# A change to a kernel

A Trainium2 kernel in Tile. Each change is traced through the code before it is run; then its result is given, and at the end why.

## The inputs

From the reference program:

~~~python
D_MODEL = 1024
BATCH = 1
SEQ = 512
DEPTH = 2
GRID_W = 64
CHUNK = 128
EPS = 1e-6
MIX_WIDTH = D_MODEL
RET_HEADS = 8
RET_DH = (MIX_WIDTH // 2) // RET_HEADS
RET_WIDTH = RET_HEADS * RET_DH
ROPE_BASE = 10000.0
NA_HEADS = 8
NA_DH = (MIX_WIDTH // 2) // NA_HEADS
NA_WIDTH = NA_HEADS * NA_DH
NA_WIN_R = 8
NA_WIN_C = 16
NA_QBLK = 16
AB_IN_DIM = 4 * RET_WIDTH + 3 * NA_WIDTH
SSD_INNER = 2 * D_MODEL
SSD_HEADDIM = 64
SSD_HEADS = SSD_INNER // SSD_HEADDIM
SSD_GROUPS = 4
SSD_HPG = SSD_HEADS // SSD_GROUPS
SSD_STATE = 128
SSD_CONV = 5
SSD_XBC = SSD_INNER + 2 * SSD_GROUPS * SSD_STATE
SSD_IN_DIM = SSD_INNER + SSD_XBC + 2 * SSD_HEADS
FFN_DIM = 2816
FFN_CONV = 3
N_EVEN = (DEPTH + 1) // 2
N_ODD = DEPTH // 2
kernel_name = 'hybrid_retention_natten_ssd_encoder'
~~~

The reference program's inputs, by name, type and shape:

~~~text
x: float32 [1, 512, 1024]
norm_mix_pre: float32 [2, 1024]
norm_mix_post: float32 [2, 1024]
norm_ffn_pre: float32 [2, 1024]
norm_ffn_post: float32 [2, 1024]
ab_w_in: float32 [1, 1024, 3584]
ab_ret_decay_logit: float32 [1, 2, 8]
ab_ret_gn_g: float32 [1, 512]
ab_na_rpb: float32 [1, 8, 15, 31]
ab_w_out: float32 [1, 1024, 1024]
c_w_in: float32 [1, 1024, 5184]
c_conv_w: float32 [1, 5, 3072]
c_conv_b: float32 [1, 3072]
c_dt_bias: float32 [1, 2, 32]
c_a_log: float32 [1, 2, 32]
c_d_skip: float32 [1, 32]
c_norm_g: float32 [1, 2048]
c_w_out: float32 [1, 2048, 1024]
ffn_w_up: float32 [2, 1024, 5632]
ffn_conv_w: float32 [2, 3, 5632]
ffn_conv_b: float32 [2, 5632]
ffn_w_down: float32 [2, 2816, 1024]
~~~

## The kernel

This version passes the check below.

~~~python
from contextlib import ExitStack
import concourse.bass as bass
import concourse.tile as tile
from concourse import mybir
from concourse.masks import make_identity
F32 = mybir.dt.float32
R32 = mybir.dt.float32r
BF16 = mybir.dt.bfloat16
AF = mybir.ActivationFunctionType
ALU = mybir.AluOpType
PSUM = bass.MemoryType.PSUM
DRAM = bass.MemoryType.DRAM
P = 128
S = 512
NT = S // P
D = 1024
KD = D // P
EPS = 1e-6
FFN = 2816
NF = FFN // P
class Env:
    def __init__(self, ctx, tc):
        self.tc, self.nc = tc, tc.nc
        nc = self.nc
        pool = lambda name, bufs, **kw: ctx.enter_context(tc.tile_pool(name=name, bufs=bufs, **kw))
        self.const = pool("const", 1)
        self.res = pool("res", 1)
        self.wst = pool("wst", 3)
        self.whi = pool("whi", 4)
        self.wlo = pool("wlo", 4)
        self.gain = pool("gain", 2)
        self.tmp = pool("tmp", 7)
        self.small = pool("small", 6)
        pool("pad", 1).tile([P, 32], F32, name="pad")
        self.mm = pool("mm", 4, space=PSUM)
        self.px = pool("px", 4, space=PSUM)
        self.dram = pool("dram", 1, space=DRAM)
        head = self.const.tile([P, 96 + P], F32, name="head")
        self.ident, self.mhalf = head[:, 96:], head[:, 0:1]
        make_identity(nc, self.ident)
        nc.vector.memset(self.mhalf, -0.5)
        self.x = self.res.tile([P, NT, D], F32, name="x")
        self.xh = self.res.tile([P, KD, S], R32, name="xh")
        self.xl = self.res.tile([P, KD, S], R32, name="xl")
        self.late, self.xs = [], {}
    def wunit(self, src, parts=None):
        nc = self.nc
        st = self.wst.tile([P, 1024], F32, name="wst")
        nc.sync.dma_start(st, src)
        halves = slice(0, 512), slice(512, 1024)
        if parts is None:
            hi, lo = self.whi.tile([P, 1024], R32, name="whi"), self.wlo.tile([P, 1024], R32, name="wlo")
            with self.tc.high_priority(60):
                self.split(hi, lo, st)
            return [(hi[:, c], lo[:, c]) for c in halves]
        with self.tc.high_priority(60):
            for j, c in enumerate(halves):
                self.split(parts[j], parts[j + 2], st[:, c])
        return [(parts[j], parts[j + 2]) for j in range(2)]
    def bcast(self, row):
        g = self.gain.tile([P, D], F32, name="gain")
        self.nc.sync.dma_start(g, row.partition_broadcast(P))
        return g
    def split(self, hi, lo, src):
        self.nc.scalar.copy(hi, src)
        self.nc.vector.tensor_tensor(lo, src, hi.bitcast(F32), op=ALU.subtract)
    def mm3(self, out, lh, ll, rh, rl, first, last):
        mm = self.nc.tensor.matmul
        mm(out, lh, rh, start=first, stop=False)
        mm(out, ll, rh, start=False, stop=False)
        mm(out, lh, rl, start=False, stop=last)
    def together(self, products, inputs):
        for m in products:
            for i in inputs:
                self.tc.add_manual_dep(m.ins, i.ins.name, mybir.DependencyInfo(
                    mybir.DependencyClass.Sync, mybir.DependencyReason.DATA))
    def proj_fm(self, out, w, c0=0, c1=S):
        for k in range(KD):
            hi, lo = w[k // 4]
            c = slice(k % 4 * P, k % 4 * P + P)
            self.mm3(out[:, c0:c1], hi[:, c], lo[:, c],
                     self.xh[:, k, c0:c1], self.xl[:, k, c0:c1], k == 0, k == KD - 1)
    def inv_rms(self, name, a, b=None):
        nc = self.nc
        v = self.small.tile([P, 1], F32, name="v_" + name)
        nc.vector.tensor_scalar(v, a, EPS, b, op0=ALU.add, **({"op1": ALU.add} if b is not None else {}))
        r = self.small.tile([P, 1], F32, name="r_" + name)
        nc.gpsimd.tensor_tensor(r, v, self.mhalf, op=ALU.pow)
        return r
    def sumsq(self, src, n, name):
        s = self.small.tile([P, 1], F32, name=name)
        w = src.shape[-1]
        junk = self.tmp.tile([P, w], BF16, name="junk", tag="tmp")
        self.nc.scalar.activation(junk, src, AF.Square, scale=float(n) ** -0.5, accum_out=s)
        return s
    def norm(self, t, g_pre):
        nc = self.nc
        ss = self.sumsq(self.x[:, t, :], D, "ssx")
        r = self.inv_rms("x", ss)
        self.xs[t] = []
        for h in range(2):
            c = slice(h * 512, (h + 1) * 512)
            xs = self.tmp.tile([P, 512], F32, name="xs", tag="tmp")
            nc.vector.scalar_tensor_tensor(xs, self.x[:, t, c], r, g_pre[:, c], op0=ALU.mult, op1=ALU.mult)
            self.xs[t].append(xs)
    def turn(self, t):
        nc = self.nc
        for h, xs in enumerate(self.xs[t]):
            pt = self.px.tile([P, 4, P], F32, name="pt", tag="px")
            for j in range(4):
                nc.tensor.transpose(pt[:, j], xs[:, j * P:(j + 1) * P], self.ident)
            o = (slice(None), slice(h * 4, h * 4 + 4), slice(t * P, (t + 1) * P))
            self.split(self.xh[o], self.xl[o], pt)
    def post_half(self, st, t, n, ps, g_post, eng=None, m=None):
        nc = self.nc
        s = self.sumsq(ps, D, f"ssm{n}")
        if m is None:
            m = self.tmp.tile([P, 512], F32, name="mg", tag="tmp")
        (eng or nc.vector).tensor_tensor(m, ps, g_post[:, n * 512:(n + 1) * 512], op=ALU.mult)
        st.setdefault(t, []).append((s, m))
    def finish(self, steps, st, done):
        for step in steps.split():
            t = int(step[1])
            if step[0] == "x":
                self.post_norm(st, t)
            elif step[0] == "s":
                done(t)
            elif t in self.xs:
                self.turn(t)
    def flush(self):
        if self.late:
            self.late.pop(0)()
    def post_norm(self, st, t):
        nc = self.nc
        (s0, m0), (s1, m1) = st[t]
        r = self.inv_rms("m", s0, s1)
        for h, m in enumerate((m0, m1)):
            xs = self.x[:, t, h * 512:(h + 1) * 512]
            nc.vector.scalar_tensor_tensor(xs, m, r, xs, op0=ALU.mult, op1=ALU.add)
DOWN = ("x0 s0", "x1 s1 t0", "x2 s2 t1", "x3 s3")
LATE = ("t2", "t3")
def down_tm(E, batches, w_dram, act, g_post, done, extra):
    st, ps = {}, {}
    nk = w_dram.shape[1] * 2
    k0 = [0, 0]
    for b, parts in enumerate(batches):
        last = b == len(batches) - 1
        ws = [(n, k0[n] + 2 * i, w_dram[n, k0[n] // 2 + i]) for n, u in parts for i in range(u)]
        ws = [(n, k, E.wunit(w, extra(i) if last else None)) for i, (n, k, w) in enumerate(ws)]
        for n, u in parts:
            k0[n] += 2 * u
        for t in range(NT):
            tt = slice(t * P, (t + 1) * P)
            for n, k1, w in ws:
                if k1 == 0:
                    late = len(ps) >= NT and last and len(parts) > 1 and t == 0
                    ps[n, t] = (E.px if late else E.mm).tile([P, 512], F32, name="mm", tag="px" if late else "mm")
                for i in range(2):
                    ah, al = act(k1 + i)
                    E.mm3(ps[n, t], ah[:, tt], al[:, tt], *w[i], k1 + i == 0, k1 + i == nk - 1)
                if k1 + 2 == nk:
                    E.post_half(st, t, n, ps[n, t], g_post)
            if last:
                E.finish(DOWN[t], st, done)
    E.late += [lambda s=s: E.finish(s, st, done) for s in LATE]
def ffn(E, w_up, cw, w_down, g_post_row, done):
    nc, tc = E.nc, E.tc
    with ExitStack() as ctx:
        hp = ctx.enter_context(tc.tile_pool(name="ffn_h", bufs=NF))
        cp = ctx.enter_context(tc.tile_pool(name="ffn_c", bufs=1))
        cwt = cp.tile([P, 2, NF, 4], F32, name="cwt")
        nc.sync.dma_start(cwt, cw)
        hs = []
        def conv(ps, s, f):
            w = lambda i: cwt[:, s, f, i:i + 1]
            o = E.tmp.tile([P, S], F32, name=f"cv{s}", tag="tmp")
            nc.scalar.activation(o, ps, AF.Identity, scale=w(1), bias=w(3))
            nc.vector.scalar_tensor_tensor(o[:, 1:], ps[:, :S - 1], w(0), o[:, 1:], op0=ALU.mult, op1=ALU.add)
            nc.vector.scalar_tensor_tensor(o[:, :S - 1], ps[:, 1:], w(2), o[:, :S - 1], op0=ALU.mult, op1=ALU.add)
            return o
        def tail(f, pg, pv):
            g = conv(pg, 0, f)
            nc.scalar.activation(g, g, AF.Gelu_apprx_tanh)
            v = conv(pv, 1, f)
            nc.vector.tensor_tensor(v, g, v, op=ALU.mult)
            h = (hp.tile([P, S], R32, name="hh"), hp.tile([P, S], R32, name="hl"))
            E.split(*h, v)
            hs.append(h)
        extra = lambda i=0: [hp.tile([P, S], R32, name=n) for n in ("hh", "hh", "hl", "hl")]
        w0 = [[E.wunit(w_up[s, f], extra() if 2 * f + s >= 2 else None) for s in range(2)] for f in range(2)]
        p0 = [[E.mm.tile([P, S], F32, name="mm") for s in range(2)] for f in range(2)]
        for c in range(2):
            for i in range(4):
                f, s = i // 2, i % 2
                E.proj_fm(p0[f][s], w0[f][s], c * 256, c * 256 + 256)
                if c == 0 and i in (1, 2):
                    E.flush()
        for f in range(2):
            tail(f, *p0[f])
        for f in range(2, NF):
            ps = []
            for s in range(2):
                w = E.wunit(w_up[s, f])
                ps.append(E.mm.tile([P, S], F32, name="mm"))
                E.proj_fm(ps[-1], w)
            tail(f, *ps)
        g_post = E.bcast(g_post_row)
        batches = [[(0, u)] for u in (2, 2, 2, 2, 2, 1)] + [[(1, u)] for u in (2, 2, 1, 6)]
        down_tm(E, batches, w_down, lambda k: hs[k], g_post, done, lambda i: extra() if i not in (2, 3) else None)
def log1p_exp_neg(E, alloc, z):
    nc = E.nc
    e, s, q, r = (alloc(n) for n in "esqr")
    nc.vector.scalar_tensor_tensor(e, z, -1.0, z, op0=ALU.mult, op1=ALU.min)
    nc.scalar.activation(e, e, AF.Exp)
    nc.vector.tensor_scalar(s, e, 2.0, None, op0=ALU.add)
    nc.vector.reciprocal(s, s)
    nc.vector.tensor_tensor(s, s, e, op=ALU.mult)
    nc.vector.tensor_tensor(q, s, s, op=ALU.mult)
    nc.vector.tensor_scalar(r, q, 2.0 / 15, 2.0 / 13, op0=ALU.mult, op1=ALU.add)
    for c in (11, 9, 7, 5, 3, 1):
        nc.vector.tensor_tensor(r, r, q, op=ALU.mult)
        nc.vector.tensor_scalar(r, r, 2.0 / c, None, op0=ALU.add)
    nc.vector.tensor_tensor(r, r, s, op=ALU.mult)
    return r
NPAIR = 4
TOEP = S + 3 * P
NA_PAIRS = ((0, 1), (2, 3), (1, 2), (3, 4), (5, 6), (4, 5), (6, 7))
NA_BLK = ((0, 0, 1), (1, 2, 3), (3, 3, 4), (4, 5, 6))
NA_KIND = (0, 1, 1, 2)
OUT_ORDER = (1, 0, 6, 4, 5, 2, 3, 7)
PAIRS = (
    "nq rq rk nk rg d s1 s0 a0 a1 v0 w0 s3 s2 a2 a3 v2 w1 w2 n w3 o",
    "rq rk nk nq rg d s1 s0 a0 a1 v0 s3 w0 s2 a2 a3 v2 w1 w2 w3 o n",
    "rq rk nk nq rg d s1 s0 a0 a1 v0 w0 s2 a2 s3 a3 w1 w2 v2 n w3 o",
    "rq rk rg nk nq d s1 s0 s2 a0 a1 v0 a2 a3 s3 v2 w1 w2 w0 n w3 o",
)
def mixer0(E, w0, w_v, w_fm, tabs, dist_d, logit, gn, bias, w_out, g_post_row, done):
    nc, tc = E.nc, E.tc
    with ExitStack() as ctx:
        pool = lambda name, bufs: ctx.enter_context(tc.tile_pool(name=name, bufs=bufs))
        one, two, sd, bp = pool("m0", 1), pool("m0b", 2), pool("m0s", 7), pool("m0n", 2)
        rot = one.tile([P, 2, S], F32, name="rot")
        nc.sync.dma_start(rot, tabs)
        dist = one.tile([P, TOEP], F32, name="dist")
        nc.sync.dma_start(dist, dist_d)
        bones = one.tile([P, P], F32, name="bones")
        nc.vector.memset(bones, 0.0)
        for h in range(2):
            nc.vector.memset(bones[h * 64:h * 64 + 64, h * 64:h * 64 + 64], 1.0 / 64)
        zg = one.tile([P, 48], F32, name="zg")
        z, gnt = zg[:, :16], zg[:, 16:16 + NPAIR]
        nc.sync.dma_start(z, logit.partition_broadcast(P))
        nc.sync.dma_start(gnt, gn)
        lp = log1p_exp_neg(E, lambda n: one.tile([P, 16], F32, name="lp_" + n), z)
        lg = one.tile([P, 2, 8], F32, name="lg")
        lgv = lg.rearrange("p a b -> p (a b)")
        nc.vector.scalar_tensor_tensor(lgv, z, 0.0, lp, op0=ALU.min, op1=ALU.subtract)
        nc.vector.tensor_scalar(lg[:, 1], lg[:, 1], -1.0, None, op0=ALU.mult)
        rv = one.tile([P, NT, 512], F32, name="rv")
        nvd = E.dram.tile([8, 64, 512], F32, name="nvd")
        for s in range(2):
            ps = [E.mm.tile([P, 512], F32, name="mm") for _ in range(NT)]
            for u in range(4):
                w = w0.pop(0) if w0 else E.wunit(w_v[s, u])
                for t in range(NT):
                    tt = slice(t * P, (t + 1) * P)
                    for i in range(2):
                        k = 2 * u + i
                        E.mm3(ps[t], E.xh[:, k, tt], E.xl[:, k, tt], *w[i], k == 0, k == KD - 1)
            for t in range(NT):
                if s == 0:
                    pv = ps[t].rearrange("p (h d) -> p h d", h=8)
                    mu = E.small.tile([P, 8], F32, name="mu")
                    nc.vector.tensor_reduce(mu, pv, axis=mybir.AxisListType.X, op=ALU.add)
                    nc.vector.scalar_tensor_tensor(
                        rv[:, t].rearrange("p (h d) -> p h d", h=8),
                        mu.rearrange("p (h o) -> p h o", o=1).broadcast_to([P, 8, 64]), -1.0 / 64, pv,
                        op0=ALU.mult, op1=ALU.add)
                else:
                    nv = E.tmp.tile([P, 512], F32, name="nv", tag="tmp")
                    nc.scalar.copy(nv, ps[t])
                    nc.sync.dma_start(nvd[2 * t:2 * t + 2].rearrange("r c d -> (r c) d"), nv)
        nvt = []
        for i, pr in enumerate(NA_PAIRS):
            v = one.tile([P, 512], F32, name=f"nvt{i}")
            for j, g in enumerate(pr):
                nc.sync.dma_start(v[j * 64:j * 64 + 64], nvd[:, g * 8:g * 8 + 8])
            nvt.append(v)
        cat = [one.tile([P, S], F32, name=f"cat{i}") for i in range(KD)]
        def stack(nm, src):
            ts = []
            for h in range(2):
                t = one.tile([P] + list(src.shape[1:]), R32, name=f"{nm}{h}")
                a, b = slice(h * 64, h * 64 + 64), slice(64 - h * 64, 128 - h * 64)
                nc.scalar.copy(t[a], src[a])
                nc.vector.tensor_tensor(t[b], src[a], t[a].bitcast(F32), op=ALU.subtract)
                ts.append(t)
            return ts
        lows = {}
        zero = E.tmp.tile([P, S], F32, name="zero", tag="tmp")
        nc.gpsimd.memset(zero, 0.0)
        for nm in ("rq", "nk"):
            lows[nm] = [one.tile([P, S], R32, name=f"{nm}l{h}") for h in range(2)]
            for h in range(2):
                b = slice(64 - h * 64, 128 - h * 64)
                nc.scalar.copy(lows[nm][h][b], zero[b])
        def twice(nm, src, scale=1.0):
            ts, ls = [], lows[nm]
            for h in range(2):
                t = one.tile([P, S], R32, name=f"{nm}{h}")
                a, b = slice(h * 64, h * 64 + 64), slice(64 - h * 64, 128 - h * 64)
                nc.scalar.activation(t[a], src[a], AF.Copy, scale=scale)
                nc.vector.scalar_tensor_tensor(ls[h][a], src[a], scale, t[a].bitcast(F32), op0=ALU.mult, op1=ALU.subtract)
                nc.scalar.activation(t[b], src[a], AF.Copy, scale=scale)
                ts.append(t)
            return ts, ls
        def project(p, o, nm):
            i = ("rk", "rq", "rg", "nq", "nk").index(nm)
            w = E.wunit(w_fm[i, p])
            ps = E.mm.tile([P, S], F32, name="mm")
            E.proj_fm(ps, w)
            if i < 2:
                a = E.tmp.tile([P, S], F32, name="ra", tag="tmp")
                b = E.tmp.tile([P, S], F32, name="rb", tag="tmp")
                nc.scalar.activation(a, ps, AF.Copy, scale=1.0 if i else 0.125)
                for j in range(4):
                    nc.sync.dma_start(b[32 * j:32 * j + 32], a[32 * (j ^ 1):32 * (j ^ 1) + 32])
                nc.gpsimd.tensor_tensor(b, b, rot[:, 1], op=ALU.mult)
                nc.vector.tensor_tensor(a, a, rot[:, 0], op=ALU.mult)
                nc.vector.tensor_tensor(a, a, b, op=ALU.add)
                o[nm] = (twice if i else stack)(nm, a)
            elif i == 2:
                o[nm] = two.tile([P, S], F32, name=nm)
                nc.scalar.activation(o[nm], ps, AF.Silu)
            elif i == 3:
                o[nm] = stack(nm, ps.rearrange("p (r b c) -> p b r c", r=8, b=4))
            else:
                o[nm] = twice(nm, ps, 0.125)
        def decays(p, o):
            o["toep"] = []
            for h in range(2):
                t = two.tile([P, TOEP], F32, name="toep")
                c = 2 * p + h
                nc.vector.tensor_scalar(t, dist, lg[:, 1, c:c + 1], None, op0=ALU.mult)
                nc.vector.scalar_tensor_tensor(t, dist, lg[:, 0, c:c + 1], t, op0=ALU.mult, op1=ALU.min)
                nc.scalar.activation(t, t, AF.Exp)
                o["toep"].append(t)
        def ret_scores(p, o, i):
            o["sd", i] = []
            for h in range(2):
                ps = E.px.tile([P, S], F32, name="sc", tag="px")
                kt, (qt, ql) = o["rk"][h][:, i * P:(i + 1) * P], o["rq"]
                nc.tensor.matmul(ps, kt, qt[h], start=True, stop=False)
                nc.tensor.matmul(ps, kt, ql[h], start=False, stop=True)
                m = sd.tile([P, S], F32, name="sd", tag="sd")
                w = nc.vector.tensor_tensor(m, ps, o["toep"][h][:, 384 - i * P:384 - i * P + S], op=ALU.mult)
                o["sd", i].append((m, w))
        def ret_values(p, o, i):
            if i == 0:
                o["ry"] = E.px.tile([P, S], F32, name="y", tag="px")
            ms, ws = [], []
            with tc.high_priority(150):
                for j in (i, i + 1):
                    for h in range(2):
                        c = (2 * p + h) * 64
                        m, w = o["sd", j][h]
                        ms.append(nc.tensor.matmul(o["ry"][h * 64:h * 64 + 64], rv[:, j, c:c + 64], m,
                                                   start=j == 0, stop=j == NT - 1))
                        ws.append(w)
            E.together(ms, ws)
        def ret_norm(p, o):
            y = o["ry"]
            sq = sd.tile([P, S], F32, name="sq", tag="sd")
            nc.scalar.activation(sq, y, AF.Square)
            vp = E.px.tile([P, S], F32, name="var", tag="px")
            nc.tensor.matmul(vp, bones, sq, start=True, stop=True)
            rs = sd.tile([P, S], F32, name="rs", tag="sd")
            nc.vector.tensor_scalar(rs, vp, EPS, None, op0=ALU.add)
            nc.scalar.activation(rs, rs, AF.Sqrt)
            nc.vector.reciprocal(rs, rs)
            nc.gpsimd.tensor_tensor(rs, rs, o["rg"], op=ALU.mult)
            nc.vector.scalar_tensor_tensor(cat[p], y, gnt[:, p:p + 1], rs, op0=ALU.mult, op1=ALU.mult)
        groups = lambda ap: ap.rearrange("p (r g c) -> p g r c", r=8, g=8)
        def nb_softmax(p, o, i):
            h, bb = i // 2, i % 2
            if bb == 0:
                o["bt", h] = bp.tile([P, 3, 256], F32, name="nbias")
                nc.sync.dma_start(o["bt", h], bias[2 * p + h])
            ps = E.px.tile([P, 2, 256], F32, name="sc", tag="px")
            e = sd.tile([P, 2, 256], F32, name="e", tag="sd")
            mx = E.small.tile([P, 2], F32, name="mx")
            sm = E.small.tile([P, 2], F32, name="sm")
            for j in range(2):
                b = 2 * bb + j
                g0 = NA_BLK[b][0]
                pj = ps[:, j].rearrange("p (g r c) -> p g r c", g=4, r=8)
                qt, (kt, kl) = o["nq"][h].rearrange("p b r c -> p b (r c)")[:, b], o["nk"]
                nc.tensor.matmul(pj, qt, groups(kt[h])[:, g0:g0 + 4], start=True, stop=False)
                nc.tensor.matmul(pj, qt, groups(kl[h])[:, g0:g0 + 4], start=False, stop=True)
                nc.vector.tensor_tensor_reduce(e[:, j], ps[:, j], o["bt", h][:, NA_KIND[b]], op0=ALU.add, op1=ALU.max,
                                               scale=1.0, scalar=-3e38, accum_out=mx[:, j:j + 1])
            nc.vector.tensor_scalar(mx, mx, -1.0, None, op0=ALU.mult)
            for j in range(2):
                nc.scalar.activation(e[:, j], e[:, j], AF.Exp, bias=mx[:, j:j + 1], accum_out=sm[:, j:j + 1])
            nc.vector.reciprocal(sm, sm)
            for j in range(2):
                nc.vector.tensor_scalar(e[:, j], e[:, j], sm[:, j:j + 1], None, op0=ALU.mult)
            o["e", i] = e
        def nb_weights(p, o, i):
            pt = E.px.tile([P, 2, 2, P], F32, name="pt", tag="px")
            for j in range(2):
                for k in range(2):
                    nc.tensor.transpose(pt[:, j, k], o["e", i][:, j, k * P:(k + 1) * P], E.ident)
            o["w", i] = sd.tile([P, 2, 2, P], F32, name="w", tag="sd")
            (nc.scalar.copy if i % 2 else nc.vector.tensor_copy)(o["w", i], pt)
        def nb_values(p, o):
            y = E.px.tile([P, 4, P], F32, name="y", tag="px")
            for b in range(4):
                for i in range(2):
                    for h in range(2):
                        c = (2 * p + h) * 64
                        nc.tensor.matmul(y[h * 64:h * 64 + 64, b], nvt[NA_BLK[b][1 + i]][:, c:c + 64],
                                         o["w", 2 * h + b // 2][:, b % 2, i], start=i == 0, stop=i == 1)
            nc.scalar.copy(cat[4 + p].rearrange("p (r b c) -> p b r c", r=8, b=4),
                           y.rearrange("p b (r c) -> p b r c", r=8))
        os = [{} for _ in range(NPAIR)]
        for p in range(NPAIR):
            for step in PAIRS[p].split():
                q = p + (step[0] == "+")
                step = step.strip("+")
                if step in ("rk", "rq", "nq", "nk", "rg"):
                    project(q, os[q], step)
                else:
                    f = dict(d=decays, s=ret_scores, v=ret_values, n=ret_norm, a=nb_softmax, w=nb_weights, o=nb_values)
                    f[step[0]](q, os[q], *map(int, step[1:]))
        for k in OUT_ORDER:
            E.split(E.xh[:, k], E.xl[:, k], cat[k])
        g_post = E.bcast(g_post_row)
        dead = (), ("rk0", "rk1", "rq0", "rq1"), ("rql0", "rql1", "nq0", "nq1"), ("nk0", "nk1", "nkl0", "nkl1"), (), ()
        extra = lambda i: [one.tile([P, S], R32, name="x", tag=t) for t in dead[i]] or None
        down_tm(E, ([(0, 2)], [(0, 2), (1, 4)]), w_out, lambda i: (E.xh[:, OUT_ORDER[i]], E.xl[:, OUT_ORDER[i]]), g_post, done, extra)
NG = 4
HPG = 8
SSD_H = NG * HPG
SLOTS = (
    "G s0 s1 t6 t7 s2 i0 h0 t8 t9 S h1 p0 i1 n0 h2 h4 h3 p1 i2 n6 n1 h5 n7 i3 n9 p2 N n3 n4 n2 n5 h6 h7 p3 n8 r N",
    "s0 G s1 s2 h0 i0 i1 o0 h1 h2 o1 p0 h4 h3 p1 h5 i2 n0 n1 p2 n6 n3 h6 n7 n2 n9 N i3 n8 h7 p3 n4 r n5 N",
    "G s0 s1 o0 h2 o1 s2 h0 h1 i1 i0 p0 h3 p1 h4 i2 n0 h5 N n1 n3 p2 n2 n4 i3 h6 h7 p3 n5 r N",
    "t9 G h0 s0 s1 o0 t8 h4 s2 h2 i0 t6 o1 t7 S h1 h3 p0 i1 p1 i2 i3 h5 p2 h6 h7 p3",
)
TAIL = ("x0 s0", "x1 s1", "x2 s2 t0", "x3 s3 t1")
def mixer1(E, w_dt, w_fm, cw, dtc, cols, mask, w_out, g_post_row, done):
    nc, tc = E.nc, E.tc
    C = P
    H, H2 = SSD_H, 2 * SSD_H
    with ExitStack() as ctx:
        pool = lambda name, bufs: ctx.enter_context(tc.tile_pool(name=name, bufs=bufs))
        one, two, four = pool("m1", 1), pool("m1b", 2), pool("m1d", 4)
        few = pool("m1s", 1)
        few.tile([P, 32], F32, name="pad")
        cwt = few.tile([P, NG, 6, 6], F32, name="cwt")
        nc.sync.dma_start(cwt, cw)
        um = one.tile([P, P], F32, name="um")
        nc.sync.dma_start(um, mask)
        col = few.tile([P, 2, 4 * NG], F32, name="col")
        nc.sync.dma_start(col, cols)
        mean = few.tile([P, 1], F32, name="mean")
        nc.vector.memset(mean, 1.0 / 512)
        xd = E.dram.tile([NT, P, D], F32, name="xd")
        for t in range(NT):
            nc.sync.dma_start(xd[t], E.x[:, t, :])
        tok = one.tile([P, 3, NT, H2], F32, name="tok")
        ddt = one.tile([P, NT, H], F32, name="ddt")
        etot = one.tile([P, H2, NT], F32, name="etot")
        pd = E.dram.tile([H2, S], F32, name="pd")
        yd = E.dram.tile([H2, S], F32, name="yd")
        def steps():
            st = E.wst.tile([P, 512], F32, name="wst")
            nc.sync.dma_start(st, w_dt)
            wh = E.whi.tile([P, 512], R32, name="whi")
            wl = E.wlo.tile([P, 512], R32, name="wlo")
            E.split(wh, wl, st)
            ps = E.mm.tile([P, S], F32, name="mm")
            for k in range(KD):
                c = slice(k * H2, k * H2 + H2)
                E.mm3(ps[:H2], wh[:, c], wl[:, c], E.xh[:, k], E.xl[:, k], k == 0, k == KD - 1)
            bc = few.tile([P, 2], F32, name="bc")
            nc.sync.dma_start(bc, dtc)
            nc.scalar.activation(bc[:, 1:2], bc[:, 1:2], AF.Exp)
            nc.vector.tensor_scalar(bc[:, 1:2], bc[:, 1:2], -1.0, None, op0=ALU.mult)
            half = lambda name: E.tmp.tile([P, 256], F32, name=name, tag="tmp")
            chunks = lambda ap: ap.rearrange("p (c l) -> p c l", c=2)
            z, la, pf, tm = half("z"), half("la"), half("pf"), half("tm")
            for i in range(2):
                nc.scalar.activation(z[i * H2:i * H2 + H2], ps[:H2, i * 256:i * 256 + 256], AF.Identity,
                                     bias=bc[:H2, 0:1])
            with tc.tile_pool(name="lp", bufs=1) as lpp:
                dt = lpp.tile([P, 256], F32, name="dt")
                sw = lpp.tile([P, 256], F32, name="sw")
                ysc = lpp.tile([P, 256], F32, name="ysc")
                msk = half("msk")
                lp = log1p_exp_neg(E, lambda n: lpp.tile([P, 256], F32, name="lp_" + n), z)
                nc.vector.scalar_tensor_tensor(dt, z, 0.0, lp, op0=ALU.max, op1=ALU.add)
                nc.vector.tensor_scalar(la, dt, bc[:, 1:2], None, op0=ALU.mult)
                nc.vector.memset(msk, 1.0)
                nc.vector.memset(chunks(msk)[:, :, 0:1], 0.0)
                nc.vector.tensor_tensor_scan(pf, msk, la, 0.0, op0=ALU.mult, op1=ALU.add)
                ones = lpp.tile([P, P], F32, name="ones")
                diag = lpp.tile([P, 2, P], F32, name="diag")
                tot = lpp.tile([P, 2, 1], F32, name="tot")
                nc.vector.tensor_copy(tot, chunks(pf)[:, :, C - 1:C])
                for i in range(2):
                    r = slice(i * H2 + H, i * H2 + H2)
                    nc.vector.tensor_tensor(pf[r], pf[r], la[r], op=ALU.subtract)
                nc.vector.tensor_tensor(chunks(tm), tot.broadcast_to([P, 2, C]), chunks(pf), op=ALU.subtract)
                et = lpp.tile([P, 2], F32, name="et")
                nc.scalar.activation(et, tot.rearrange("p c o -> p (c o)"), AF.Exp)
                nc.vector.memset(ones, 1.0)
                for c in range(2):
                    nc.vector.tensor_scalar(diag[:, c], E.ident, et[:, c:c + 1], None, op0=ALU.mult)
                pe = E.px.tile([P, 2, P], F32, name="pe", tag="px")
                nc.tensor.matmul(pe.rearrange("p c n -> p (c n)"), ones, diag.rearrange("p c n -> p (c n)"),
                                 start=True, stop=True)
                nc.scalar.copy(etot.rearrange("p h (i c) -> p c i h", i=2), pe.rearrange("p c (i h) -> p c i h", i=2))
                for i in range(2):
                    r = slice(i * H2, i * H2 + H2)
                    nc.sync.dma_start(pd[:, i * 256:i * 256 + 256], pf[r])
                    f, b = slice(i * H2, i * H2 + H), slice(i * H2 + H, i * H2 + H2)
                    nc.scalar.activation(ysc[f], pf[f], AF.Exp)
                    nc.scalar.activation(ysc[b], tm[b], AF.Exp)
                    nc.scalar.activation(sw[f], tm[f], AF.Exp)
                    nc.scalar.activation(sw[b], pf[b], AF.Exp)
                    nc.sync.dma_start(yd[:, i * 256:i * 256 + 256], ysc[r])
                nc.vector.tensor_tensor(sw, sw, dt, op=ALU.mult)
                for i, s in enumerate((pf, dt, sw)):
                    pt = E.px.tile([P, 2, 2, H2], F32, name="pt", tag="px")
                    for c in range(2):
                        nc.tensor.transpose(pt[:, c].rearrange("p i h -> p (i h)"), s[:, c * C:(c + 1) * C], E.ident)
                    nc.scalar.copy(tok[:, i].rearrange("p (i c) h -> p c i h", i=2), pt)
            nc.vector.tensor_tensor(ddt, tok[:, 1, :, :H], tok[:, 1, :, H:], op=ALU.subtract)
        def rows(i, dr, g, c):
            o = dr * H + g * HPG
            return tok[:, i, c, o:o + HPG].rearrange("p (h o) -> p h o", o=1).broadcast_to([P, HPG, 64])
        hv = lambda ap: ap.rearrange("p (h d) -> p h d", h=HPG)
        def to_tok(src, dst):
            pt = E.px.tile([P, NT, P], F32, name="pt", tag="px")
            for c in range(NT):
                nc.tensor.transpose(pt[:, c], src[:, c * C:(c + 1) * C], E.ident)
            nc.scalar.copy(dst, pt)
        def project(o, i, ps=None):
            g = o["g"]
            if ps is None:
                w = E.wunit(w_fm[g, i])
                ps = E.mm.tile([P, S], F32, name="mm")
                E.proj_fm(ps, w)
            if i >= 6:
                r = four.tile([P, S], F32, name="z")
                o["silu"].append((r, ps, i))
                return
            r = (one if i == 0 else two if i == 1 else four).tile(
                [P, S], F32, name="bf" if i == 0 else "cf" if i == 1 else "xf")
            wc = lambda j: cwt[:, g, i, j:j + 1]
            nc.scalar.activation(r, ps, AF.Identity, scale=wc(2), bias=wc(5))
            for j, d in ((1, 1), (3, -1), (0, 2), (4, -2)):
                a, b = (slice(d, None), slice(0, S - d)) if d > 0 else (slice(0, S + d), slice(-d, None))
                nc.vector.scalar_tensor_tensor(r[:, a], ps[:, b], wc(j), r[:, a], op0=ALU.mult, op1=ALU.add)
            o["silu"].append((r, r, i))
        def silus(o):
            r, src, i = o["silu"][-1]
            lead = nc.scalar.activation(r, src, AF.Silu)
            with tc.issue_after(lead.ins):
                for r, src, _ in o["silu"][:-1]:
                    nc.scalar.activation(r, src, AF.Silu)
            for r, _, i in o["silu"]:
                o["t"][i] = r
                if i == 0:
                    o["bt"] = one.tile([P, NT, P], F32, name="bt")
                    to_tok(r, o["bt"])
                elif 2 <= i < 6:
                    if "x" not in o:
                        o["x"] = two.tile([P, NT, 512], F32, name="xt")
                    to_tok(r, o["x"][:, :, (i - 2) * P:(i - 1) * P])
            o["silu"] = []
        def products(o):
            pg = E.px.tile([P, NT, P], F32, name="pg", tag="px")
            for c in range(NT):
                cc = slice(c * C, (c + 1) * C)
                nc.tensor.matmul(pg[:, c], o["t"][0][:, cc], o["t"][1][:, cc], start=True, stop=True)
            o["gt"] = one.tile([P, NT, P], F32, name="gt")
            nc.scalar.copy(o["gt"], pg)
        def state(o, dr, i):
            g = o["g"]
            c = i if dr == 0 else NT - 1 - i
            xs = E.tmp.tile([P, 512], F32, name="xs", tag="tmp")
            nc.vector.tensor_tensor(hv(xs), hv(o["x"][:, c]), rows(2, dr, g, c), op=ALU.mult)
            ps = E.px.tile([P, 512], F32, name="st", tag="px")
            nc.tensor.matmul(ps, o["bt"][:, c], xs, start=True, stop=True)
            ns = one.tile([P, 512], F32, name=f"state{dr}{i}")
            if i == 0:
                nc.scalar.copy(ns, ps)
            else:
                h = dr * H + g * HPG
                nc.vector.tensor_tensor(hv(ns), hv(o["st"][dr, i - 1]), etot[:, h:h + HPG, c:c + 1].broadcast_to([P, HPG, 64]),
                                        op=ALU.mult)
                nc.vector.tensor_tensor(ns, ps, ns, op=ALU.add)
            o["st"][dr, i] = ns
        def head(o, j):
            g = o["g"]
            h = g * HPG + j
            pb = [three.tile([P, S], F32, name="pb", bufs=3) for _ in range(2)]
            for dr in range(2):
                nc.sync.dma_start(pb[dr], pd[dr * H + h].partition_broadcast(P))
            e = three.tile([P, NT, C], F32, name="e")
            ds = ys.tile([P, NT, C], F32, name="ds")
            for c in range(NT):
                cc = slice(c * C, (c + 1) * C)
                nc.scalar.activation(e[:, c], pb[0][:, cc], AF.Identity, scale=-1.0, bias=tok[:, 0, c, h:h + 1])
                nc.vector.scalar_tensor_tensor(e[:, c], pb[1][:, cc], tok[:, 0, c, H + h:H + h + 1], e[:, c],
                                               op0=ALU.subtract, op1=ALU.max)
                nc.scalar.activation(ds[:, c], um, AF.Identity, scale=ddt[:, c, h:h + 1], bias=tok[:, 1, c, H + h:H + h + 1])
            nc.scalar.activation(e, e, AF.Exp, scale=-1.0)
            nc.vector.tensor_tensor(e, e, o["gt"], op=ALU.mult)
            o["m"][j] = e, nc.vector.tensor_tensor(e, e, ds, op=ALU.mult)
        def inter(o, q):
            g = o["g"]
            ysc = E.gain.tile([P, 2, S], F32, name="gain")
            for j in range(2):
                nc.sync.dma_start(ysc[j * 64:j * 64 + 64],
                                  yd.rearrange("(r h) s -> h r s", r=2)[g * HPG + 2 * q + j].partition_broadcast(64))
            y = ys.tile([P, S], F32, name="y")
            d, x = col[:, 0, g * 4 + q:g * 4 + q + 1], o["t"][2 + q]
            for dr in range(2):
                pi = E.px.tile([P, 3, C], F32, name="pi", tag="px")
                for i in range(NT - 1):
                    c = i + 1 if dr == 0 else NT - 2 - i
                    nc.tensor.matmul(pi[:, c - 1 + dr], o["st"][dr, i][:, q * P:(q + 1) * P],
                                     o["t"][1][:, c * C:(c + 1) * C], start=True, stop=True)
                cc = slice(C, S) if dr == 0 else slice(0, S - C)
                ti = E.tmp.tile([P, 384], F32, name="ti", tag="tmp")
                nc.vector.tensor_tensor(ti, pi.rearrange("p c l -> p (c l)"), ysc[:, dr, cc], op=ALU.mult)
                if dr == 0:
                    nc.vector.tensor_scalar(y[:, :C], x[:, :C], d, None, op0=ALU.mult)
                    nc.vector.scalar_tensor_tensor(y[:, cc], x[:, cc], d, ti, op0=ALU.mult, op1=ALU.add)
                else:
                    nc.vector.tensor_tensor(y[:, cc], y[:, cc], ti, op=ALU.add)
            o["yi"][q] = y
        def pair(o, q):
            f = o["g"] * 4 + q
            y = o["yi"][q]
            py = E.px.tile([P, S], F32, name="py", tag="px")
            ms = [o["m"][2 * q + j] for j in range(2)]
            for c in range(NT):
                for j in range(2):
                    E.together([nc.tensor.matmul(py[j * 64:j * 64 + 64, c * C:(c + 1) * C],
                                                 o["x"][:, c, (2 * q + j) * 64:(2 * q + j + 1) * 64], ms[j][0][:, c],
                                                 start=True, stop=True)], [w for _, w in ms])
            nc.vector.tensor_tensor(y, py, y, op=ALU.add)
            nc.vector.tensor_tensor(y, y, o["t"][6 + q], op=ALU.mult)
            sq = (last if q == 0 else E.tmp).tile([P, S], F32, name="sq", tag="ssq" if q == 0 else "tmp")
            nc.scalar.activation(sq, y, AF.Square)
            if q == 0:
                o["sq"] = sq
            else:
                nc.gpsimd.tensor_tensor(o["sq"], o["sq"], sq, op=ALU.add)
            yh, yl = four.tile([P, S], R32, name="yh"), four.tile([P, S], R32, name="yl")
            nc.scalar.activation(yh, y, AF.Identity, scale=col[:, 1, f:f + 1])
            nc.vector.scalar_tensor_tensor(yl, y, col[:, 1, f:f + 1], yh.bitcast(F32), op0=ALU.mult, op1=ALU.subtract)
            o["y"].append((yh, yl))
        def rms(o):
            pss = E.px.tile([P, NT], F32, name="pss", tag="px")
            for c in range(NT):
                nc.tensor.matmul(pss[:, c:c + 1], o["sq"][:, c * C:(c + 1) * C], mean, start=True, stop=True)
            ss = few.tile([P, NT], F32, name="ss", bufs=2)
            nc.vector.tensor_scalar(ss, pss, EPS, None, op0=ALU.add)
            o["r"] = few.tile([P, NT], F32, name="rg", bufs=2)
            nc.gpsimd.tensor_tensor(o["r"], ss, E.mhalf.broadcast_to([P, NT]), op=ALU.pow)
        def out_mm(o, t, ws):
            ps = E.mm.tile([P, 512], F32, name="mm")
            tt = slice(t * P, (t + 1) * P)
            for k in range(4):
                yh, yl = o["y"][k]
                E.mm3(ps, yh[:, tt], yl[:, tt], *ws[k], k == 0, k == 3)
            return ps
        def out_tile(o, n, t, ws, fin=None, ps=None):
            g = o["g"]
            ns = slice(n * 512, n * 512 + 512)
            if ps is None:
                ps = out_mm(o, t, ws)
            acc, r = E.x[:, t, ns], o["r"][:, t:t + 1]
            if g == 0:
                nc.scalar.activation(acc, ps, AF.Identity, scale=r)
            elif g < NG - 1:
                nc.vector.scalar_tensor_tensor(acc, ps, r, acc, op0=ALU.mult, op1=ALU.add)
            else:
                m = three.tile([P, 512], F32, name="m", tag="e")
                nc.vector.scalar_tensor_tensor(m, ps, r, acc, op0=ALU.mult, op1=ALU.add)
                nc.sync.dma_start(acc, xd[t, :, ns])
                fin(t, n, m)
        def out(o, n):
            ws = E.wunit(w_out[o["g"], n, 0]) + E.wunit(w_out[o["g"], n, 1])
            for t in range(NT):
                out_tile(o, n, t, ws)
        gs = [dict(g=g, t={}, st={}, m={}, yi={}, y=[], silu=[]) for g in range(NG)]
        def tiles(o, *ii):
            for i in ii:
                project(o, i)
            silus(o)
        w0 = [E.wunit(w_fm[0, i]) for i in range(3)]
        p0 = [E.mm.tile([P, S], F32, name="mm") for _ in range(3)]
        for c in range(2):
            for i, (w, ps) in enumerate(zip(w0, p0)):
                E.proj_fm(ps, w, c * 256, c * 256 + 256)
                if c == 0 and i > 0:
                    E.flush()
        for i in range(3):
            project(gs[0], i, p0[i])
        steps()
        three, ys, last = pool("m1e", 5), pool("m1y", 2), pool("m1f", 1)
        tiles(gs[0], 3)
        tiles(gs[0], 4, 5)
        for g, o in enumerate(gs):
            nx = gs[g + 1] if g + 1 < NG else None
            for step in SLOTS[g].split():
                a, i = step[0], int(step[1:] or 0)
                if a == "G":
                    products(o)
                elif a == "o":
                    out(gs[g - 1], i)
                elif a == "s":
                    state(o, 0, i)
                    state(o, 1, i)
                elif a == "h":
                    head(o, i)
                elif a == "i":
                    inter(o, i)
                elif a == "p":
                    pair(o, i)
                elif a == "r":
                    rms(o)
                elif a == "t":
                    project(o, i)
                elif a == "n":
                    project(nx, i)
                else:
                    silus(o if a == "S" else nx)
        g_post = E.bcast(g_post_row)
        st = {}
        def fin(t, n, m):
            E.post_half(st, t, n, m, g_post, None, four.tile([P, 512], F32, name="mg", tag="z"))
        t4 = lambda pool, tags: [pool.tile([P, 512], R32, name="wo", tag=t) for t in tags]
        xt = two.tile([P, 4, 512], R32, name="wo", tag="xt")
        ws = [E.wunit(w_out[NG - 1, 0, 0]) + E.wunit(w_out[NG - 1, 0, 1]),
              E.wunit(w_out[NG - 1, 1, 0], t4(one, ("state00", "state10", "state01", "state11"))) + E.wunit(w_out[NG - 1, 1, 1], [xt[:, i] for i in range(4)])]
        first = [out_mm(gs[-1], 0, ws[n]) for n in range(2)]
        rms(gs[-1])
        for t in range(NT):
            for n in range(2):
                out_tile(gs[-1], n, t, ws[n], fin, first[n] if t == 0 else None)
            E.finish(TAIL[t], st, done)
        E.late += [lambda s=s: E.finish(s, st, done) for s in LATE]
def trunk(tc, x, norms, ab, ssd, ffns, out):
    nc = tc.nc
    with ExitStack() as ctx:
        E = Env(ctx, tc)
        w0 = []
        for t in range(NT):
            nc.sync.dma_start(E.x[:, t, :], x[t * P:(t + 1) * P])
            if t == 0:
                g0 = E.bcast(norms[0, 0])
            else:
                w0.append(E.wunit(ab[0][0, len(w0)]))
        for t in range(NT):
            E.norm(t, g0)
            E.turn(t)
        def then(row):
            g = []
            def done(t):
                if not g:
                    g.append(E.bcast(row))
                E.norm(t, g[0])
            return done
        def store(t):
            E.xs.pop(t, None)
            for h in range(2):
                c = slice(h * 512, h * 512 + 512)
                nc.sync.dma_start(out[t * P:(t + 1) * P, c], E.x[:, t, c])
        mixer0(E, w0, *ab, norms[0, 1], then(norms[0, 2]))
        ffn(E, *ffns[0], norms[0, 3], then(norms[1, 0]))
        mixer1(E, *ssd, norms[1, 1], then(norms[1, 2]))
        ffn(E, *ffns[1], norms[1, 3], store)
        while E.late:
            E.flush()
def _cols(w):
    f = w.shape[1]
    return w.reshape(KD, P, f // P, P).transpose(2, 1, 0, 3).reshape(f // P, P, 1024)
def _rows(w, order=None):
    k, n = w.shape
    w = w.reshape(k // P, P, n // 512, 512)
    if order is not None:
        w = w[list(order)]
    return w.reshape(k // 256, 2, P, n // 512, 512).transpose(3, 0, 2, 1, 4).reshape(n // 512, k // 256, P, 1024)
def _rotary_tables(np):
    half = 32
    inv = np.float32(1.0) / np.float32(10000.0) ** (np.arange(half, dtype=np.float32) / np.float32(half))
    ang = np.arange(S, dtype=np.float32)[:, None] * inv[None].astype(np.float32)
    c, s = np.cos(ang).T.astype(np.float32), np.sin(ang).T.astype(np.float32)
    return np.stack([np.concatenate([c, c, c, c]), np.concatenate([-s, s, -s, s])], 1)
def _na_bias(np, rpb):
    r = np.arange(8)
    out = np.empty((8, P, 3, 256), np.float32)
    for kind, blk in enumerate((0, 1, 3)):
        qc = 16 * blk + np.arange(16)
        kc = min(max(16 * blk - 8, 0), 32) + np.arange(32)
        cs = np.clip(qc - 8, 0, 48)
        valid = (kc[None] >= cs[:, None]) & (kc[None] < cs[:, None] + 16)
        dc = np.clip(kc[None] - qc[:, None], -15, 15) + 15
        dr = r[None] - r[:, None] + 7
        b = rpb[:, dr[:, None, :, None], dc[None, :, None, :]]
        b = np.where(valid[None, None, :, None, :], b, np.float32(-1e30))
        out[:, :, kind] = b.reshape(8, 8, 16, 8, 4, 8).transpose(0, 1, 2, 4, 3, 5).reshape(8, P, 256)
    return out
def _layouts(np, i):
    a = {"x": i["x"][0]}
    a["norms"] = np.stack([i[n] for n in ("norm_mix_pre", "norm_mix_post", "norm_ffn_pre", "norm_ffn_post")], 1)
    w = i["ab_w_in"][0]
    c = lambda j: w[:, 512 * j:512 * j + 512]
    a["ab_v"] = np.stack([_rows(c(2))[0], _rows(c(6))[0]])
    a["ab_fm"] = np.stack([_cols(c(j)) for j in (1, 0, 3, 4, 5)])
    a["ab_rot"] = _rotary_tables(np)
    a["ab_dist"] = np.arange(TOEP, dtype=np.float32)[None] - 384 - np.arange(P, dtype=np.float32)[:, None]
    a["ab_logit"] = i["ab_ret_decay_logit"][0].reshape(16)
    a["ab_gn"] = i["ab_ret_gn_g"][0].reshape(NPAIR, P).T
    a["ab_bias"] = _na_bias(np, i["ab_na_rpb"][0])
    a["ab_out"] = _rows(i["ab_w_out"][0], OUT_ORDER)
    w = i["c_w_in"][0]
    wz, wx, wb, wc, wd = w[:, :2048], w[:, 2048:4096], w[:, 4096:4608], w[:, 4608:5120], w[:, 5120:]
    a["c_dt"] = wd.reshape(KD, P, 2 * SSD_H).transpose(1, 0, 2).reshape(P, 512)
    a["c_fm"] = np.stack([np.concatenate([_cols(wb[:, P * g:P * g + P]), _cols(wc[:, P * g:P * g + P]),
                                          _cols(wx[:, 512 * g:512 * g + 512]), _cols(wz[:, 512 * g:512 * g + 512])])
                          for g in range(NG)])
    cw = np.concatenate([i["c_conv_w"][0], i["c_conv_b"][0][None]])
    xw, bw, cw = cw[:, :2048].reshape(6, NG, 4, P), cw[:, 2048:2560].reshape(6, NG, 1, P), cw[:, 2560:].reshape(6, NG, 1, P)
    a["c_cw"] = np.concatenate([bw, cw, xw], 2).transpose(3, 1, 2, 0)
    a["c_dtc"] = np.tile(np.stack([i["c_dt_bias"][0].reshape(-1), i["c_a_log"][0].reshape(-1)], 1), (2, 1))
    d = np.repeat(i["c_d_skip"][0].reshape(4 * NG, 2), 64, 1)
    a["c_cols"] = np.stack([d.T, i["c_norm_g"][0].reshape(4 * NG, P).T], 1)
    a["c_mask"] = np.triu(np.ones((P, P), np.float32))
    a["c_out"] = np.stack([_rows(i["c_w_out"][0][512 * g:512 * g + 512]) for g in range(NG)])
    for l in range(2):
        w = i["ffn_w_up"][l]
        a[f"f{l}_up"] = np.stack([_cols(w[:, s * FFN:(s + 1) * FFN]) for s in range(2)])
        cw = np.concatenate([i["ffn_conv_w"][l], i["ffn_conv_b"][l][None]])
        a[f"f{l}_cw"] = cw.reshape(4, 2, NF, P).transpose(3, 1, 2, 0)
        a[f"f{l}_down"] = _rows(i["ffn_w_down"][l])
    return {n: np.ascontiguousarray(v) for n, v in a.items()}
def build(tc, ap, out):
    trunk(
        tc, ap["x"], ap["norms"],
        [ap["ab_" + n] for n in ("v", "fm", "rot", "dist", "logit", "gn", "bias", "out")],
        [ap["c_" + n] for n in ("dt", "fm", "cw", "dtc", "cols", "mask", "out")],
        [[ap[f"f{l}_{n}"] for n in ("up", "cw", "down")] for l in range(2)],
        out,
    )
def kernel(**inputs):
    import numpy as np
    import concourse.bacc as bacc
    from concourse.bass_utils import run_bass_kernel_spmd
    arrays = _layouts(np, {n: np.asarray(v) for n, v in inputs.items()})
    nc = bacc.Bacc("TRN2", target_bir_lowering=False, num_devices=1, dynamic_dma_scratch_size=1024)
    ap, feed = {}, {}
    for n, v in arrays.items():
        feed["in_" + n] = v
        ap[n] = nc.dram_tensor("in_" + n, v.shape, mybir.dt.from_np(v.dtype), kind="ExternalInput").ap()
    out = nc.dram_tensor("out_0", (S, D), F32, kind="ExternalOutput").ap()
    with tile.TileContext(nc) as tc:
        build(tc, ap, out)
    r = run_bass_kernel_spmd(nc, [feed], core_ids=[0])
    return r.results[0]["out_0"].reshape(1, S, D)
~~~

## The check

Each version is built for the chip and then run in the instruction-level simulator with its race detector on. The run must end, and the outputs must be finite and agree with the reference within bounds. A version can fail by a data race, a semaphore race, a deadlock, NaN or inf, wrong values, a read of memory that it has not written, or a refusal by the build. The simulator fills memory that was never written with NaN and refuses most reads of bytes that still belong to an earlier tile. Tile gives a tile its slot at its first write; tiles of one tag take their slots in the order in which the code first writes them, while other ready work may be reordered; a deadlock over slots is found when the kernel is built.

## Change 1, to the kernel above

~~~diff
--- before.py
+++ after.py
@@ -6,6 +6,7 @@
 F32 = mybir.dt.float32
 R32 = mybir.dt.float32r
 BF16 = mybir.dt.bfloat16
+U32 = mybir.dt.uint32
 AF = mybir.ActivationFunctionType
 ALU = mybir.AluOpType
 PSUM = bass.MemoryType.PSUM
@@ -469,8 +470,7 @@
         xd = E.dram.tile([NT, P, D], F32, name="xd")
         for t in range(NT):
             nc.sync.dma_start(xd[t], E.x[:, t, :])
-        tok = one.tile([P, 3, NT, H2], F32, name="tok")
-        ddt = one.tile([P, NT, H], F32, name="ddt")
+        tok = one.tile([P, 2, NT, H2], F32, name="tok")
         etot = one.tile([P, H2, NT], F32, name="etot")
         pd = E.dram.tile([H2, S], F32, name="pd")
         yd = E.dram.tile([H2, S], F32, name="yd")
@@ -484,7 +484,7 @@
             for k in range(KD):
                 c = slice(k * H2, k * H2 + H2)
                 E.mm3(ps[:H2], wh[:, c], wl[:, c], E.xh[:, k], E.xl[:, k], k == 0, k == KD - 1)
-            bc = few.tile([P, 2], F32, name="bc")
+            bc = few.tile([P, 3], F32, name="bc")
             nc.sync.dma_start(bc, dtc)
             nc.scalar.activation(bc[:, 1:2], bc[:, 1:2], AF.Exp)
             nc.vector.tensor_scalar(bc[:, 1:2], bc[:, 1:2], -1.0, None, op0=ALU.mult)
@@ -532,12 +532,15 @@
                     nc.scalar.activation(sw[b], pf[b], AF.Exp)
                     nc.sync.dma_start(yd[:, i * 256:i * 256 + 256], ysc[r])
                 nc.vector.tensor_tensor(sw, sw, dt, op=ALU.mult)
-                for i, s in enumerate((pf, dt, sw)):
+                ex = lpp.tile([P, 256], F32, name="lp_e")
+                nc.vector.tensor_scalar(ex, dt, 1e-20, None, op0=ALU.max)
+                nc.scalar.activation(ex, ex, AF.Ln)
+                nc.vector.scalar_tensor_tensor(ex, pf, bc[:, 2:3], ex, op0=ALU.mult, op1=ALU.add)
+                for i, s in enumerate((ex, sw)):
                     pt = E.px.tile([P, 2, 2, H2], F32, name="pt", tag="px")
                     for c in range(2):
                         nc.tensor.transpose(pt[:, c].rearrange("p i h -> p (i h)"), s[:, c * C:(c + 1) * C], E.ident)
                     nc.scalar.copy(tok[:, i].rearrange("p (i c) h -> p c i h", i=2), pt)
-            nc.vector.tensor_tensor(ddt, tok[:, 1, :, :H], tok[:, 1, :, H:], op=ALU.subtract)
         def rows(i, dr, g, c):
             o = dr * H + g * HPG
             return tok[:, i, c, o:o + HPG].rearrange("p (h o) -> p h o", o=1).broadcast_to([P, HPG, 64])
@@ -592,7 +595,7 @@
             g = o["g"]
             c = i if dr == 0 else NT - 1 - i
             xs = E.tmp.tile([P, 512], F32, name="xs", tag="tmp")
-            nc.vector.tensor_tensor(hv(xs), hv(o["x"][:, c]), rows(2, dr, g, c), op=ALU.mult)
+            nc.vector.tensor_tensor(hv(xs), hv(o["x"][:, c]), rows(1, dr, g, c), op=ALU.mult)
             ps = E.px.tile([P, 512], F32, name="st", tag="px")
             nc.tensor.matmul(ps, o["bt"][:, c], xs, start=True, stop=True)
             ns = one.tile([P, 512], F32, name=f"state{dr}{i}")
@@ -607,20 +610,17 @@
         def head(o, j):
             g = o["g"]
             h = g * HPG + j
-            pb = [three.tile([P, S], F32, name="pb", bufs=3) for _ in range(2)]
+            pb = [three.tile([P, NT, C], F32, name="pb", bufs=5) for _ in range(2)]
             for dr in range(2):
                 nc.sync.dma_start(pb[dr], pd[dr * H + h].partition_broadcast(P))
+            for dr in range(2):
+                for c in range(NT):
+                    nc.scalar.activation(pb[dr][:, c], pb[dr][:, c], AF.Identity, scale=1.0 - 2 * dr,
+                                         bias=tok[:, 0, c, dr * H + h:dr * H + h + 1])
+            nc.vector.copy_predicated(pb[1], um.bitcast(U32).rearrange("p (o l) -> p o l", o=1).broadcast_to([P, NT, C]), pb[0])
             e = three.tile([P, NT, C], F32, name="e")
-            ds = ys.tile([P, NT, C], F32, name="ds")
-            for c in range(NT):
-                cc = slice(c * C, (c + 1) * C)
-                nc.scalar.activation(e[:, c], pb[0][:, cc], AF.Identity, scale=-1.0, bias=tok[:, 0, c, h:h + 1])
-                nc.vector.scalar_tensor_tensor(e[:, c], pb[1][:, cc], tok[:, 0, c, H + h:H + h + 1], e[:, c],
-                                               op0=ALU.subtract, op1=ALU.max)
-                nc.scalar.activation(ds[:, c], um, AF.Identity, scale=ddt[:, c, h:h + 1], bias=tok[:, 1, c, H + h:H + h + 1])
-            nc.scalar.activation(e, e, AF.Exp, scale=-1.0)
-            nc.vector.tensor_tensor(e, e, o["gt"], op=ALU.mult)
-            o["m"][j] = e, nc.vector.tensor_tensor(e, e, ds, op=ALU.mult)
+            nc.scalar.activation(e, pb[1], AF.Exp)
+            o["m"][j] = e, nc.vector.tensor_tensor(e, e, o["gt"], op=ALU.mult)
         def inter(o, q):
             g = o["g"]
             ysc = E.gain.tile([P, 2, S], F32, name="gain")
@@ -841,7 +841,8 @@
     cw = np.concatenate([i["c_conv_w"][0], i["c_conv_b"][0][None]])
     xw, bw, cw = cw[:, :2048].reshape(6, NG, 4, P), cw[:, 2048:2560].reshape(6, NG, 1, P), cw[:, 2560:].reshape(6, NG, 1, P)
     a["c_cw"] = np.concatenate([bw, cw, xw], 2).transpose(3, 1, 2, 0)
-    a["c_dtc"] = np.tile(np.stack([i["c_dt_bias"][0].reshape(-1), i["c_a_log"][0].reshape(-1)], 1), (2, 1))
+    sign = np.repeat(np.array([-1, 1], np.float32), SSD_H)
+    a["c_dtc"] = np.tile(np.stack([i["c_dt_bias"][0].reshape(-1), i["c_a_log"][0].reshape(-1), sign], 1), (2, 1))
     d = np.repeat(i["c_d_skip"][0].reshape(4 * NG, 2), 64, 1)
     a["c_cols"] = np.stack([d.T, i["c_norm_g"][0].reshape(4 * NG, P).T], 1)
     a["c_mask"] = np.triu(np.ones((P, P), np.float32))
~~~

### Trace

1. Hunks in order.
 - `U32` is a new dtype name.
 - `tok` goes from 3 planes to 2, and `ddt` goes away (pool `one`).
 - `bc` goes from `[P, 2]` to `[P, 3]` (pool `few`).
 - A new tile `ex` in `lpp` is named `"lp_e"`. It gets max, Ln and a fused multiply-add. The transpose loop shrinks from `(pf, dt, sw)` to `(ex, sw)`.
 - `state` reads `rows(1, ...)` instead of `rows(2, ...)`.
 - `head`: `pb` becomes `[P, NT, C]` with 5 slots, `ds` disappears from `ys`, and a predicated copy and a single Exp replace the max and the dt factor.
 - `_layouts`: `c_dtc` gains a `sign` column.

2. Host array. `np.repeat([-1, 1], 32)` gives 64 values, and `c_dt_bias` and `c_a_log` flatten to 64 (2 directions by 32 heads). The stack on axis 1 is `[64, 3]`, and the tile by `(2, 1)` makes `[128, 3]`, float32. `dma_start(bc, dtc)` fills all three columns of 128 partitions before `bc[:, 2:3]` is read. Partition `i*64 + dr*32 + h` holds -1 for dr 0 and +1 for dr 1, which matches the slices `f` and `b`.

3. Slot of `ex`. Does `"lp_e"` collide with live bytes? `alloc("e")` in `log1p_exp_neg` made the earlier `lp_e`, whose last accessor is `nc.vector.tensor_tensor(s, s, e, op=ALU.mult)`. The returned tile is `r`, i.e. `lp_r`, so nothing later reads the old `e`. The first write of `ex`, the `max`, comes well after it and its inputs do not depend on anything waiting for `ex`. The one slot turns over without a cycle.

4. Values of `ex`. `max(dt, 1e-20)` keeps Ln's input positive, with a result of at least about -46. Could softplus reach exact zero and bring -inf? The max closes that. Then `pf * sign + ln dt`: forward gives `ln dt - pf`, backward `ln dt + pf`. Two inputs, `pf` and `ex`, both span 128 SBUF partitions from 0, and the pointer scalar does too. The transpose through the identity is given only finite numbers here. `pf` itself is still sent to `pd` unaltered by `dma_start(pd[...], pf[r])`.

5. Plane indices. The loop now writes `tok[:, 0]` from `ex` and `tok[:, 1]` from `sw`; each copy covers `[P, 2, 2, 64]`, the full plane. `rows(1, ...)` therefore reads `sw`, as plane 2 did. Remaining readers of `tok`: `rows`, and `head` with plane 0 only. `ddt` has no reader left. No stale index remains.

6. Head algebra. Let partition k be source and l target. Old forward exponent: `-(pf[k] - pf[l])`; old backward: `pfb[k] - pfb[l]`; the max followed by a negated Exp picked the smaller, and `ds` was `dt_f` where `um` is 1 and `dt_b` elsewhere.
 New dr 0: scale `1.0 - 0`, so `pf[l] - pf[k] + ln dt_f`. New dr 1: scale -1.0, so `-pfb[l] + pfb[k] + ln dt_b`. `um` is `triu`, 1 for l >= k. For l > k the forward exponent is the nonpositive one, for l < k the backward one, and on the diagonal both were 0 and `ds` took `dt_f`; the new copy also takes `pb[0]` there. Exp of the sum supplies the dt factor. The product with `gt` remains.

7. Overflow. The side not selected can be a large positive exponent. Is Exp ever applied to it? `copy_predicated(pb[1], mask, pb[0])` replaces those elements before `activation(e, pb[1], AF.Exp)`, so Exp sees only nonpositive decay plus ln dt. No inf arises.

8. Predicated copy operands. The mask bits are 0x3f800000 or 0, so nonzero exactly where um is 1. Shape: `[P, 1, 128]` broadcast to `[P, 4, 128]`, matching both `pb` tiles. All are in SBUF from partition 0, so the start-partition comparison the Trainium skill gives for `CopyPredicated` is met. The Trainium skill does not say the builder's argument order or mask dtype rule; an integer view and order destination, mask, data are what the line assumes. This is the residual doubt.

9. DMA shape. Destination is now `[P, 4, 128]` and source `[P, 512]`. Does a differing shape get refused? `dma_start(v[j * 64:j * 64 + 64], nvd[:, g * 8:g * 8 + 8])` already pairs `[64, 512]` with `[8, 8, 512]`, so equal element counts with different dims are accepted in this program. Both run 512 contiguous elements per partition.

10. Slots in `head`. Each head writes two `pb`, in code order, 5 slots: head 0 takes two, head 1 two, head 2 one more and waits for head 0's. `pb` is freed by the copy (pb[0]) and Exp (pb[1]). Exp waits for an `e` slot, 5 of them. Tightest run, group 3: `h0 h4 h2 h1 h3 p0` holds five `e` before `p0` frees heads 0 and 1; `h5` follows `p1`. Group 0: `h2 h4 h3 p1` holds three, with h0 and h1 freed by `p0`. So no sixth `e` is needed before a pair. The last group's `m` tiles use tag `e` after all pairs. Dropping `ds` only removes a wait; `y` keeps its own two slots.

11. `pair` and ordering. `o["m"][j]` still holds `(e, instruction)`; `E.together` uses the new product by `gt`, which is each `e`'s last writer. The in-place `pb` activations, copy and Exp are tracked tile accesses, so the ACT to DVE to ACT chain has waits. Matmul start flags are untouched.

12. Space. `pb` grows by 2 × 2048 = 4096 bytes; `ds` returns 2 × 2048 = 4096; `tok` returns 1024 and `ddt` 512. In the `lpp` phase `ex` shares a slot. Net change is downward at both peaks, apart from 4 bytes in `bc`, a tile of padded granularity.

13. Weighing. No race, slot cycle, unwritten read or wrong index was found. The riskiest new access is the `copy_predicated` with a broadcast integer mask; the integer bitcast, matching shapes and equal start partitions close what the page facts can close. A smaller risk is rounding in ln followed by Exp, of the order of fp32 error in exponents of the old size. The forecast is a pass.

Verdict before the run: it passes the check (chance of passing: 83 in 100).

### Result

The version passed the check. It also gave the right result on a Trainium2 chip.

## Why change 1 passed

A near version produced NaN or inf:

~~~text
NonfiniteError: dt.float32@pb_6005_set:[[512, 128], [1, 128]]_acted has 635 nonfinite elements, 3.875732421875%
~~~

From that version to this one:

~~~diff
--- before.py
+++ after.py
@@ -616,9 +616,10 @@
             for dr in range(2):
                 for c in range(NT):
-                    nc.scalar.activation(pb[dr][:, c], pb[dr][:, c], AF.Exp, scale=1.0 - 2 * dr,
+                    nc.scalar.activation(pb[dr][:, c], pb[dr][:, c], AF.Identity, scale=1.0 - 2 * dr,
                                          bias=tok[:, 0, c, dr * H + h:dr * H + h + 1])
             nc.vector.copy_predicated(pb[1], um.bitcast(U32).rearrange("p (o l) -> p o l", o=1).broadcast_to([P, NT, C]), pb[0])
             e = three.tile([P, NT, C], F32, name="e")
-            o["m"][j] = e, nc.vector.tensor_tensor(e, pb[1], o["gt"], op=ALU.mult)
+            nc.scalar.activation(e, pb[1], AF.Exp)
+            o["m"][j] = e, nc.vector.tensor_tensor(e, e, o["gt"], op=ALU.mult)
         def inter(o, q):
             g = o["g"]
~~~

The riskiest place is `head`. Each direction's tile covers the full target range, so on the unwanted side of the diagonal its exponent is the opposite sign of a decay: for dr 0, `pf[l] - pf[k] + ln dt` grows large where l < k, and for dr 1 the mirror case where l > k. What keeps the kernel finite is order. `AF.Identity` only builds the exponents, `copy_predicated(pb[1], ..., pb[0])` chooses the decaying side with `um`, and only then does `nc.scalar.activation(e, pb[1], AF.Exp)` run, on nonpositive decay plus ln dt.

The near version put `AF.Exp` in the place of `AF.Identity`, before the choice. Its message names a `pb` activation output with 635 nonfinite elements, 3.87573%, which is 635 of 16384, one [128, 128] chunk. Overflow of the unchosen side is the likely reading; the message does not say which direction or chunk. The choice drops that side, so whether those values would have reached an output is not run; the check also refuses them on the way.

Ln is kept finite by `tensor_scalar(ex, dt, 1e-20, None, op0=ALU.max)`, so `tok[:, 0]` is finite. These rules come from the code and the message.

The trace in hindsight. The forecast was right. Step 7 decided it: it asked whether Exp ever meets the unselected side and closed that with the copy standing before Exp, the line that the near version's failure bears out. Step 6 supplied the algebra for it. The counts hold: `pb` grows by 2 × 2048 = 4096 bytes, `ds` returns 4096, `tok` 1024 and `ddt` 512, and five `e` tiles are held before `p0` in the last group. The result settles step 8's doubt about argument order and mask type, which rested on a guess, and step 13's about rounding in Ln followed by Exp.

To carry over. When two masked decay factors are folded into one exponential, check that the selection comes before Exp, since the unselected side holds a positive exponent that can overflow even though it is thrown away.
